# A change to a kernel

A Trainium2 kernel in raw Bass. Each change is traced through the code before it is run; then its result is given, and at the end why.

## The inputs

From the reference program:

~~~python
D_MODEL = 1024
BATCH = 1
SEQ = 1024
DEPTH = 2
DEC_BATCH = 1
DEC_SEQ = 32
PAST_LEN = 256
CHUNK = 64
N_MIXERS = 2
N_GDN_LAYERS = (DEPTH + 1) // 2
N_MLSTM_LAYERS = DEPTH // 2
GDN_HEADS = 8
GDN_DK = 128
GDN_DV = 128
GDN_KW = GDN_HEADS * GDN_DK
GDN_VW = GDN_HEADS * GDN_DV
GDN_QKV = 2 * GDN_KW + GDN_VW
GDN_IN = GDN_QKV + GDN_VW + 2 * GDN_HEADS
CONV_W = 4
DT_MIN = 1e-3
DT_MAX = 0.1
ML_HEADS = 8
ML_DK = 64
ML_DV = 128
ML_KW = ML_HEADS * ML_DK
ML_VW = ML_HEADS * ML_DV
ML_IN = 2 * ML_KW + 2 * ML_VW + 2 * ML_HEADS
FFN_HIDDEN = ((-(-8 * D_MODEL // 3)) + 255) // 256 * 256
RMS_EPS = 1e-6
L2_EPS = 1e-6
NEG = -1e30
kernel_name = "hybrid_gdn_mlstm_streaming_step"
_drawn_inputs = setup_inputs
def setup_inputs(seed: int = 0) -> dict:
    key = jax.random.key(seed)
    ks = jax.random.split(key, 24)
    f32 = jnp.float32
    NG, NM = N_GDN_LAYERS, N_MLSTM_LAYERS
    def nrm(k, shape, s):
        return s * jax.random.normal(k, shape, f32)
    dt = jnp.exp(jax.random.uniform(ks[10], (NG, GDN_HEADS), f32, math.log(DT_MIN), math.log(DT_MAX)))
    return {
        "x_prompt": nrm(ks[0], (BATCH, SEQ, D_MODEL), 1.0),
        "x_sample": nrm(ks[1], (DEC_BATCH, DEC_SEQ, D_MODEL), 1.0),
        "state_gdn_conv": nrm(ks[2], (NG, DEC_BATCH, CONV_W - 1, GDN_QKV), 1.0),
        "state_gdn_S": nrm(ks[3], (NG, DEC_BATCH, GDN_HEADS, GDN_DK, GDN_DV), 0.1),
        "state_mlstm_C": nrm(ks[4], (NM, DEC_BATCH, ML_HEADS, ML_DK, ML_DV), 0.3),
        "state_mlstm_n": nrm(ks[5], (NM, DEC_BATCH, ML_HEADS, ML_DK), 0.3),
        "state_mlstm_m": nrm(ks[6], (NM, DEC_BATCH, ML_HEADS), 1.0),
        "norm_mix": 1.0 + nrm(ks[7], (DEPTH, D_MODEL), 0.01),
        "gdn_w_in": nrm(ks[8], (NG, D_MODEL, GDN_IN), D_MODEL ** -0.5),
        "gdn_conv_w": nrm(ks[9], (NG, CONV_W, GDN_QKV), CONV_W ** -0.5),
        "gdn_a_log": jnp.log(jax.random.uniform(ks[11], (NG, GDN_HEADS), f32, 1.0, 16.0)),
        "gdn_dt_bias": dt + jnp.log(-jnp.expm1(-dt)),
        "gdn_norm": 1.0 + nrm(ks[12], (NG, GDN_DV), 0.01),
        "gdn_w_out": nrm(ks[13], (NG, GDN_VW, D_MODEL), GDN_VW ** -0.5),
        "ml_w_in": nrm(ks[14], (NM, D_MODEL, ML_IN), D_MODEL ** -0.5),
        "ml_b_i": nrm(ks[15], (NM, ML_HEADS), 0.1),
        "ml_b_f": 3.0 + nrm(ks[16], (NM, ML_HEADS), 0.5),
        "ml_norm": 1.0 + nrm(ks[17], (NM, ML_VW), 0.01),
        "ml_w_out": nrm(ks[18], (NM, ML_VW, D_MODEL), ML_VW ** -0.5),
        "norm_ffn": 1.0 + nrm(ks[19], (DEPTH, D_MODEL), 0.01),
        "ffn_w_gu": nrm(ks[20], (DEPTH, D_MODEL, 2 * FFN_HIDDEN), D_MODEL ** -0.5),
        "ffn_w_down": nrm(ks[21], (DEPTH, FFN_HIDDEN, D_MODEL), FFN_HIDDEN ** -0.5),
        "norm_final": 1.0 + nrm(ks[22], (D_MODEL,), 0.01),
    }
def setup_inputs(seed=0):
    import zlib
    import numpy as np
    out = dict(_drawn_inputs(seed))
    spreads = {}
    factors = {'gdn_norm': 5.902, 'ml_norm': 8.0, 'norm_ffn': 4.747, 'norm_final': 5.652}
    for name, (base, spread) in spreads.items():
        noise = np.random.default_rng([zlib.crc32(name.encode()), seed]).standard_normal(out[name].shape)
        drawn = base * np.exp(spread * noise) if base else spread * noise
        out[name] = __import__('jax').numpy.asarray(drawn.astype(out[name].dtype))
    for name, factor in factors.items():
        out[name] = (out[name] * factor).astype(out[name].dtype)
    return out
~~~

## The kernel

This version passes the check below. Parts that the changes do not touch are left out, as marked.

~~~python
import math
from contextlib import ExitStack
import concourse.bass as bass
from concourse import mybir
ALU = mybir.AluOpType
ACT = mybir.ActivationFunctionType
AX = mybir.AxisListType
F32 = mybir.dt.float32
F32R = mybir.dt.float32r
BF16 = mybir.dt.bfloat16
P = 128
PROMPT = 1024
SAMPLE = 32
TOK = PROMPT + SAMPLE
D = 1024
KB = D // P
NU = 3
UNIT = TOK // NU
HEADS = 8
DK, DV = 128, 128
MDK = 64
FFN = 2816
FB = FFN // P
# ... lines 24 to 30 left out
CU = CW // NU
LEVELS = 7
RMS_EPS = 1e-6
# ... lines 34 to 38 left out
def unit_cols(n):
    return slice(n * UNIT, (n + 1) * UNIT)
def semaphores(nc, ctx, tag, again=False):
    made = []
    def sem(name):
        if again:
            made.append(nc.alloc_semaphore(name=f"{tag}_{name}"))
            return made[-1]
        return ctx.enter_context(nc.semaphore(f"{tag}_{name}"))
# ... lines 48 to 53 left out
def split_product(pe, out, w_hi, w_lo, rhs_hi, rhs_lo, first, last):
    pe.matmul(out, w_hi, rhs_hi, start=first, stop=False)
    pe.matmul(out, w_hi, rhs_lo, start=False, stop=False)
    return pe.matmul(out, w_lo, rhs_hi, start=False, stop=last)
# ... lines 58 to 61 left out
class WeightStream:
    def __init__(self, nc, tk, ctx, sem, name, ring, stages=2):
        self.nc, self.ring, self.stages, self.one = nc, ring, stages, tk.one
        buf = lambda s, *a: ctx.enter_context(nc.sbuf_tensor(f"{name}_{s}", *a))
        self.stage = buf("stage", [P, stages, KB, P], F32)
        self.hi = buf("hi", [P, ring, KB, P], F32R)
        self.lo = buf("lo", [P, ring, KB, P], F32R)
        self.landed = [sem(f"w_landed{s}") for s in range(stages)]
        self.hi_done = sem("w_hi_done")
        self.split_done = sem("w_split_done")
        self.checked, self.act_checked = sem("w_checked"), sem("act_checked")
    def start(self, pool):
        pool.sem_inc(self.split_done, self.stages)
# ... lines 75 to 77 left out
    def load(self, sp, j, slot, src):
        self.wait_stage(sp, j)
        sp.dma_start(self.stage[:, slot], src).then_inc(self.landed[slot], 16)
    def split(self, pool, j, stage_slot, landed_count, ring_slot, halves=(0, 1)):
        nc = self.nc
        pool.wait_ge(self.landed[stage_slot], landed_count)
        for h in halves:
            part = slice(h * KB // 2, (h + 1) * KB // 2)
            st, hi, lo = (t[:, s, part] for t, s in ((self.stage, stage_slot), (self.hi, ring_slot), (self.lo, ring_slot)))
            one = self.one[:][:, :, None].to_broadcast([P, KB // 2, P])
            nc.gpsimd.tensor_tensor(hi, st, one, ALU.mult).then_inc(self.hi_done, 1)
            pool.wait_ge(self.hi_done, j * 2 + (h + 1))
# ... lines 90 to 92 left out
    def wait_ready(self, pe, j):
        pe.wait_ge(self.split_done, j + self.stages + 1)
class Norm:
    BY_POOL = 3
    HALVES = (slice(0, KB // 2), slice(KB // 2, KB))
    def __init__(self, nc, tk, sem, buf, gain, slots, r):
        self.nc, self.tk, self.gain, self.slots, self.r = nc, tk, gain, slots, r
        self.g = buf("g", [P, KB], F32)
        self.g_in = sem("gain_landed")
        self.sq_done, self.ss_done, self.ln_done, self.r_done = sem("sq_done"), sem("ss_done"), sem("ln_done"), sem("r_done")
        self.h_done, self.hi_done = sem("h_done"), sem("hi_done")
        self.lo_done, self.pool_lo_done = sem("lo_done"), sem("pool_lo_done")
    def slot(self, n):
        return self.slots[n % len(self.slots)]
    def sync(self, sp):
        sp.dma_start(self.g[:], self.gain.rearrange("(k p) -> p k", p=P), allow_slow_non_contiguous=True).then_inc(self.g_in, 16)
    def tensor(self, pe):
        half = KB // 2
        for n in range(NU):
            for k in range(KB):
                if k % half == 0:
                    pe.wait_ge(self.sq_done, 2 * n + k // half + 1)
                mm = pe.matmul(self.tk.ps[:, n, 0:UNIT], self.tk.ones[:], self.slot(n)[:, k], start=k == 0, stop=k == KB - 1)
            mm.then_inc(self.ss_done, 1)
    def wait_split(self, engine, n):
        engine.wait_ge(self.lo_done, n + 1)
        engine.wait_ge(self.pool_lo_done, n + 1)
    def scalar(self, act):
        nc, tk, r = self.nc, self.tk, self.r
        nc.scalar.preload_act_table_set("natural_log_exp_and_others")
        def square(n):
            if n >= len(self.slots):
                self.wait_split(act, n - len(self.slots))
            for half in self.HALVES:
                nc.scalar.activation(self.slot(n)[:, half], tk.x[:, half, unit_cols(n)],
                                     ACT.Square).then_inc(self.sq_done, 1)
        def root(n):
            act.wait_ge(self.ss_done, n + 1)
            nc.scalar.activation(r[:, n], tk.ps[:, n, 0:UNIT], ACT.Ln, bias=tk.eps[:, 0:1],
                                 scale=1.0 / D).then_inc(self.ln_done, 1)
            act.wait_ge(self.ln_done, n + 1)
            nc.scalar.activation(r[:, n], r[:, n], ACT.Exp, scale=-0.5).then_inc(self.r_done, 1)
        def high(n):
            for i, half in enumerate(self.HALVES):
                act.wait_ge(self.h_done, 2 * n + i + 1)
                nc.scalar.copy(tk.hi[:, half, unit_cols(n)], self.slot(n)[:, half]).then_inc(self.hi_done, 1)
# ... lines 139 to 150 left out
    def vector(self, dve):
        nc, tk = self.nc, self.tk
        def low(n):
            dve.wait_ge(self.hi_done, 2 * n + 2)
            cols, mine = unit_cols(n), slice(self.BY_POOL, KB)
            nc.vector.tensor_tensor(tk.lo[:, mine, cols], self.slot(n)[:, mine],
                                    tk.hi[:, mine, cols].bitcast(F32), ALU.subtract).then_inc(self.lo_done, 1)
        dve.wait_ge(self.g_in, 16)
        for n in range(NU):
            if n == len(self.slots):
                low(n - 1)
            dve.wait_ge(self.r_done, n + 1)
# ... lines 163 to 171 left out
    def gpsimd(self, pool, n):
        pool.wait_ge(self.hi_done, 2 * n + 1)
        cols, mine = unit_cols(n), slice(0, self.BY_POOL)
        self.nc.gpsimd.tensor_tensor(self.tk.lo[:, mine, cols], self.slot(n)[:, mine],
                                     self.tk.hi[:, mine, cols].bitcast(F32), ALU.subtract).then_inc(self.pool_lo_done, 1)
def norm_phase(nc, tk, gain, tag):
    with ExitStack() as ctx:
        sem = semaphores(nc, ctx, tag)
        buf = lambda s, *a: ctx.enter_context(nc.sbuf_tensor(f"{tag}_{s}", *a))
        norm = Norm(nc, tk, sem, buf, gain, [buf(f"slot{n}", [P, KB, UNIT], F32)[:] for n in range(NU)],
                    buf("r", [P, NU, UNIT], F32))
        spilled = sem("x_spilled")
        block = ctx.enter_context(nc.Block())
        @block.sync
        def _(sp):
            norm.sync(sp)
            sp.dma_start(tk.x_dram, tk.x[:]).then_inc(spilled, 16)
            sp.wait_ge(spilled, 16)
        @block.tensor
        def _(pe):
            norm.tensor(pe)
        @block.scalar
        def _(act):
            norm.scalar(act)
        @block.vector
        def _(dve):
            norm.vector(dve)
            norm.wait_split(dve, NU - 1)
        @block.gpsimd
# ... lines 201 to 326 stand in the diff
        sem = semaphores(nc, ctx, "load")
        buf = lambda s, *a: ctx.enter_context(nc.sbuf_tensor(f"load_{s}", *a))
        rows = buf("rows", [P, 3, D], F32)
        landed = [sem(f"rows_landed{s}") for s in range(3)]
        made, turned, copied = sem("constants_made"), sem("turned"), sem("copied")
        block = ctx.enter_context(nc.Block())
        def size(c):
            return P if c < TILES - 1 else SAMPLE
        @block.sync
        def _(sp):
            for c in range(TILES):
                if c >= 3:
                    sp.wait_ge(turned, 2 * (c - 2))
                src = x_prompt[0, c * P:(c + 1) * P] if c < TILES - 1 else x_sample[0]
                sp.dma_start(rows[0:size(c), c % 3], src).then_inc(landed[c % 3], 16)
        @block.gpsimd
        def _(pool):
# ... lines 344 to 349 left out
            step(nc.gpsimd.memset(tk.ones[:], 1.0))
            step(nc.gpsimd.memset(tk.eps[:], RMS_EPS))
# ... lines 352 to 384 left out
        def _(dve):
            for c in range(TILES):
                for half in range(2):
                    dve.wait_ge(turned, 2 * c + half + 1)
                    src = ps[:, (c % 2) * 2 + half].rearrange("p (k t) -> p k t", k=4)[:, :, 0:size(c)]
                    nc.vector.tensor_copy(x[:, half * 4:half * 4 + 4, c * P:c * P + size(c)], src).then_inc(copied, 1)
            dve.wait_ge(copied, 2 * TILES)
def store_phase(nc, tk, gain, y_prompt, y_sample):
    ps, x = tk.ps, tk.x
    H = KB // 2
    with ExitStack() as ctx:
        sem = semaphores(nc, ctx, "store")
        buf = lambda s, *a: ctx.enter_context(nc.sbuf_tensor(f"store_{s}", *a))
        g = buf("g", [P, KB], F32)
        sq = buf("sq", [P, 2, KB, UNIT], F32)
        r = buf("r", [P, TOK], F32)
        rows = buf("rows", [P, 2, D], F32)
        g_in, sq_done, ss_done, ln_done, r_done, y_done = (
            sem("gain_landed"), sem("sq_done"), sem("ss_done"), sem("ln_done"), sem("r_done"), sem("y_done"))
        turned, copied, stored = sem("turned"), [sem("copied_by_act"), sem("copied_by_dve")], [sem("stored0"), sem("stored1")]
        block = ctx.enter_context(nc.Block())
# ... lines 406 to 417 left out
        def _(sp):
            sp.dma_start(g[:], gain.rearrange("(k p) -> p k", p=P), allow_slow_non_contiguous=True).then_inc(g_in, 16)
# ... lines 420 to 427 left out
        def _(pe):
            def sums(n):
                for k in range(KB):
                    if k % H == 0:
                        pe.wait_ge(sq_done, 2 * n + k // H + 1)
                    mm = pe.matmul(ps[:, 4 + n, 0:UNIT], tk.ones[:], sq[:, n % 2, k], start=k == 0, stop=k == KB - 1)
                mm.then_inc(ss_done, 1)
# ... lines 435 to 447 left out
        def _(act):
            nc.scalar.preload_act_table_set("natural_log_exp_and_others")
            def square(n):
                if n >= 2:
                    act.wait_ge(ss_done, n - 1)
                for half in (slice(0, H), slice(H, KB)):
                    nc.scalar.activation(sq[:, n % 2, half], x[:, half, unit_cols(n)], ACT.Square).then_inc(sq_done, 1)
            def root(n):
                act.wait_ge(ss_done, n + 1)
                nc.scalar.activation(r[:, unit_cols(n)], ps[:, 4 + n, 0:UNIT], ACT.Ln, bias=tk.eps[:, 0:1],
                                     scale=1.0 / D).then_inc(ln_done, 1)
                act.wait_ge(ln_done, n + 1)
                nc.scalar.activation(r[:, unit_cols(n)], r[:, unit_cols(n)], ACT.Exp, scale=-0.5).then_inc(r_done, 1)
            square(0)
            square(1)
            root(0)
            square(2)
            root(1)
            root(2)
            turn_back(act, nc.scalar.copy, 0)
        @block.vector
        def _(dve):
            dve.wait_ge(g_in, 16)
            for n in range(NU):
                dve.wait_ge(r_done, n + 1)
                for k in range(KB):
                    op = nc.vector.scalar_tensor_tensor(out=x[:, k, unit_cols(n)], in0=x[:, k, unit_cols(n)],
                                                        scalar=g[:, k:k + 1], in1=r[:, unit_cols(n)],
# ... lines 476 to 547 stand in the diff
    U = B * NU
    w_in = a["gdn_w_in"][0].rearrange("(k p) f -> p k f", p=P)
    def fill(r, l, place):
        if r == BATCHES:
            return {"A": 1, "B": 1, "T": 7}[place] if l < 4 else 0
        return {"P": (8, 5, 5)[r], "A": 2, "B": 1}[place]
    taps = {}
    for ch, start in enumerate((LEVELS, 2 * LEVELS, 2 * LEVELS + 4)):
        for tap in range(TAPS):
            taps[divmod(start + tap, LEVELS)] = (ch, tap)
    SUMS = ((0, 1), (2, 3), (), (4,), (5,), (), ())
    SQUARES = ((2, 3), (), (4, 5), (), (), (), ())
    ROOTS = ((), (0,), (1,), (2, 3), (4,), (5,), ())
    SCALED = ((), (), (0,), (1,), (2, 3), (4,), (5,))
# ... lines 562 to 565 left out
    with ExitStack() as ctx:
        sem = semaphores(nc, ctx, "gdn", again=True)
        buf = lambda s, *a: ctx.enter_context(nc.sbuf_tensor(f"gdn_{s}", *a))
        ws = WeightStream(nc, tk, ctx, sem, "gdn", 2)
# ... lines 570 to 576 left out
        gain = buf("gain", [P, 1], F32)
# ... lines 578 to 583 left out
        sq = buf("sq", [P, 2, CU], F32)
# ... lines 585 to 599 left out
        def load(sp, t, ahead, b):
            ws.load(sp, t * B + (ahead * B + b), b % 2, w_in[:, :, bass.ds(t * P + (ahead * P + b * D), P)])
        pro = gdn_prologue(nc, tk, sem, buf, a, w_in, ws, gates, conv_w, hist, gain, raw, qkv, tail_rows,
                           conv[0:2 * HEADS].rearrange("p a c -> p (a c)"))
        unit_done, evacuated = sem("unit_done"), sem("evacuated")
        conv_steps, conv_done, silu_done, z_silu_done = (sem("conv_steps"), sem("conv_done"), sem("silu_done"),
                                                         sem("z_silu_done"))
        taps_taken, frames_taken, cols_taken = sem("taps_taken"), sem("frames_taken"), sem("cols_taken")
        sq_done, ss_done, ln_done, rs_done, unit_len = (sem("sq_done"), sem("ss_done"), sem("ln_done"),
# ... lines 609 to 619 left out
        block = ctx.enter_context(nc.Block())
        @block.sync
        def _(sp):
# ... lines 623 to 626 left out
            def store(t):
                sp.wait_ge(s_done, t * 9 + 9)
                sp.sem_inc(ws.checked, 1)
                sp.dma_start(a["p_S"][0, 0, t], state[:, 0]).then_inc(s_out, 16)
                sp.dma_start(a["s_S"][0, 0, t], state[:, 1]).then_inc(s_out, 16)
            def head(t, ahead):
# ... lines 633 to 637 left out
                if ahead >= 1:
                    sp.wait_ge(s_out, t * 32 + 64)
                    sp.sem_inc(ws.checked, 1)
# ... lines 641 to 658 left out
        def _(pool):
            pro.gpsimd(pool)
            pool.sem_inc(evacuated, 2)
            pool.sem_inc(s_out, 32)
# ... lines 663 to 692 left out
        def _(pe):
            def piece(t, n, only_third=None):
                u, k = n // KB, n % KB
                b, cols = u // NU, unit_cols(u % NU)
# ... lines 697 to 704 left out
            def sums(h, i):
                pe.wait_ge(sq_done, h * 6 + (i + 1))
                if i >= 4:
                    pe.wait_ge(ln_done, h * 6 + (i - 3))
                pe.matmul(ps[:, 2 + i % 4, 0:CU], tk.ones[:], sq[:, i % 2], start=True, stop=True).then_inc(ss_done, 1)
# ... lines 710 to 719 left out
            def prepare(t, r, pieces):
# ... lines 721 to 727 left out
                for bank, ch in ((3, 1), (4, 0)):
                    if r > 0 and bank == 4:
                        pe.wait_ge(z_done, t * 24 + 8 * r)
                    for i in range(BATCHES):
                        cols = tile_cols(3 * r + i)
# ... lines 733 to 844 left out
        def _(act):
# ... lines 846 to 865 left out
            def silu(h, ch):
# ... lines 867 to 874 left out
            def square(h, i):
                if i < 2:
                    act.wait_ge(silu_done, h * 3 + 2)
                else:
                    act.wait_ge(ss_done, h * 6 + (i - 1))
                nc.scalar.activation(sq[:, i % 2], conv[:, i // 3, i % 3 * CU:(i % 3 + 1) * CU],
                                     ACT.Square).then_inc(sq_done, 1)
            def root(h, i):
# ... lines 883 to 898 left out
            def o_root(t, n):
                act.wait_ge(oss_done, t * 3 + (n + 1))
                nc.scalar.activation(o_work[n], ps[:, 4 + n, 0:UNIT], ACT.Ln, bias=tk.eps[:, 0:1],
                                     scale=1.0 / DV).then_inc(oln_done, 1)
# ... lines 903 to 1005 left out
        def _(dve):
# ... lines 1007 to 1013 left out
            def convolve(h, ch, tap):
                src, slot = raw[:, ch % 2], ch % 2
# ... lines 1016 to 1032 left out
            def scale(h, i):
                cols = slice(i % 3 * CU, (i % 3 + 1) * CU)
# ... lines 1035 to 1099 left out
            def finish(t, n):
                dve.wait_ge(ors_done, t * 3 + (n + 1))
                cols = o[:, unit_cols(n)]
# ... lines 1103 to 1154 left out
    ps = tk.ps
# ... lines 1156 to 1164 left out
    H = HEADS
    def sync(sp):
        sp.dma_start(ws.stage[:, 1, :, 0:2 * H], w_in[:, :, 4 * D:4 * D + 2 * H]).then_inc(w_landed, 16)
        sp.dma_start(rows[0:R, 0], a["gdn_conv_w"][0].rearrange("f (r c) -> (f r) c", c=P)).then_inc(small_in, 16)
        sp.dma_start(rows[0:RH, 1], a["state_gdn_conv"][0, 0].rearrange("f (r c) -> (f r) c", c=P)).then_inc(small_in, 16)
        sp.dma_start(gain[:], a["gdn_norm"].rearrange("a p -> p a"), allow_slow_non_contiguous=True).then_inc(small_in, 16)
        sp.dma_start(rate[:], a["gdn_a_log"].to_broadcast([P, H])).then_inc(small_in, 16)
        sp.dma_start(dtb[:], a["gdn_dt_bias"].to_broadcast([P, H])).then_inc(small_in, 16)
# ... lines 1173 to 1211 left out
    def scalar(act):
        nc.scalar.preload_act_table_set("natural_log_exp_and_others")
        do(act, 5, tmp[:, 1], tmp[:, 1], ACT.Exp)
        do(act, 6, tmp[:, 1], tmp[:, 1], ACT.Ln, bias=tk.one[:, 0:1])
        do(act, 8, rate[:], rate[:], ACT.Exp)
        do(act, 11, tmp[:, 2], ab[:, :, H:2 * H], ACT.Exp, scale=-1.0)
# ... lines 1218 to 1270 left out
def mlstm_phase(nc, tk, a):
    ps = tk.ps
    B = 3
    U = B * NU
# ... lines 1275 to 1278 left out
    with ExitStack() as ctx:
        sem = semaphores(nc, ctx, "ml", again=True)
        buf = lambda s, *sh: ctx.enter_context(nc.sbuf_tensor(f"ml_{s}", *sh))
        ws = WeightStream(nc, tk, ctx, sem, "ml", 3, stages=3)
        gates = buf("gates", [P, NQ + 1, TILES, HEADS], F32)
        gain = buf("gain", [P, HEADS], F32)
# ... lines 1285 to 1291 left out
        sq = buf("sq", [P, 2, UNIT], F32)
# ... lines 1293 to 1301 left out
        def load(sp, t, ahead, b):
# ... lines 1303 to 1312 left out
        unit_done, evacuated = sem("unit_done"), sem("evacuated")
# ... lines 1314 to 1318 left out
        sq_done, ss_done, v_done, ln_done, rs_done = (sem("sq_done"), sem("ss_done"), sem("v_done"), sem("ln_done"),
# ... lines 1320 to 1322 left out
        block = ctx.enter_context(nc.Block())
# ... lines 1324 to 1383 left out
        def _(pe):
            def piece(t, n):
                u, third = n // 3, n % 3
                b, cols = u // NU, unit_cols(u % NU)
# ... lines 1388 to 1402 left out
            def prepare(t, r, pieces):
# ... lines 1404 to 1408 left out
                for i in range(BATCHES):
                    cols = slice((3 * r + i) * P, (3 * r + i + 1) * P)
# ... lines 1411 to 1446 left out
            def sums(t, n):
                pe.wait_ge(sq_done, t * 3 + (n + 1))
                if n == 0:
                    pe.wait_ge(num_done, t * 9 + 9)
                    pe.wait_ge(s_done, t * 9 + 9)
                if n == 2:
                    pe.wait_ge(v_done, t * 3 + 1)
                pe.matmul(ps[:, 6 + n % 2, 0:UNIT], tk.ones[:], sq[:, n % 2], start=True, stop=True).then_inc(ss_done, 1)
# ... lines 1455 to 1482 left out
        def _(act):
# ... lines 1484 to 1504 left out
            def prepare(t, r, pieces):
# ... lines 1506 to 1510 left out
                for i in range(BATCHES):
                    c = 3 * r + i
                    op = nc.scalar.activation(q_scale[:, i], ps[:, 2, i * P:(i + 1) * P], ACT.Exp,
                                              bias=hg[:, 4, c:c + 1], scale=-1.0)
# ... lines 1515 to 1534 left out
            def head(t, more):
# ... lines 1536 to 1556 left out
                nc.scalar.activation(den[:, 0:TOK], den[:, 0:TOK], ACT.Square,
                                     scale=math.sqrt(DV * RMS_EPS)).then_inc(den2_done, 1)
# ... lines 1559 to 1577 left out
        def _(dve):
# ... lines 1579 to 1622 left out
            def head(t, more):
# ... lines 1624 to 1650 left out
                for n in range(NU):
                    dve.wait_ge(rs_done, t * 3 + (n + 1))
                    cols = num[:, unit_cols(n)]
# ... lines 1654 to 1666 left out
def mlstm_prologue(nc, tk, sem, buf, a, w_in, ws, gates, gain, m_end, qkv, v_tok, ab_t, full_rows):
    ps = tk.ps
    H = HEADS
# ... lines 1670 to 1681 left out
    def sync(sp):
        sp.dma_start(ws.stage[:, 2, :, 0:2 * H], w_in[:, :, 3 * D:3 * D + 2 * H]).then_inc(w_landed, 16)
        sp.dma_start(gain[:], a["ml_norm"][0].rearrange("(h p) -> p h", p=P), allow_slow_non_contiguous=True).then_inc(small_in, 16)
        sp.dma_start(bias_i[:], a["ml_b_i"].to_broadcast([P, H])).then_inc(small_in, 16)
        sp.dma_start(bias_f[:], a["ml_b_f"].to_broadcast([P, H])).then_inc(small_in, 16)
        sp.dma_start(m_end[:, 1], a["state_mlstm_m"][0].to_broadcast([P, H])).then_inc(small_in, 16)
    def gpsimd(pool):
        ws.start(pool)
        nc.gpsimd.memset(ws.hi[:, 2].bitcast(F32), 0.0).then_inc(zeroed, 1)
        nc.gpsimd.memset(ws.lo[:, 2].bitcast(F32), 0.0).then_inc(zeroed, 1)
# ... lines 1692 to 1694 left out
        nc.gpsimd.tensor_tensor(ws.hi[:, 2, :, 0:2 * H], st,
                                tk.one[:][:, :, None].to_broadcast([P, KB, 2 * H]), ALU.mult).then_inc(w_hi, 1)
        pool.wait_ge(w_hi, 1)
        nc.gpsimd.tensor_tensor(ws.lo[:, 2, :, 0:2 * H], st, ws.hi[:, 2, :, 0:2 * H].bitcast(F32),
                                ALU.subtract).then_inc(w_split, 1)
# ... lines 1700 to 1706 left out
    def tensor(pe):
# ... lines 1708 to 1723 left out
        pe.matmul(ps[:, 5, 0:R], tk.ones[:], flat(lf[:]), start=True, stop=True).then_inc(step, 1)
# ... lines 1725 to 1736 left out
    def scalar(act):
        nc.scalar.preload_act_table_set("natural_log_exp_and_others")
        do(act, 6, e[:], e[:], ACT.Exp)
        do(act, 7, e[:], e[:], ACT.Ln, bias=tk.one[:, 0:1])
# ... lines 1741 to 1743 left out
    def vector(dve):
# ... lines 1745 to 1749 left out
        for n in range(NU):
            dve.wait_ge(ab_done, n + 1)
            cp(ab_t[:, unit_cols(n)], ps[0:2 * H, 4 + n, 0:UNIT]).then_inc(ab_copied, 1)
# ... lines 1753 to 1775 left out
        for c in range(TILES):
# ... lines 1777 to 1780 left out
            do(n, tt, m_next, last[:, c], end[:, c], ALU.add); n += 1
        assert n == 50
        do(50, tt, gates[:, 5], gates[:, 4], end[:], ALU.subtract)
        do(52, tt, gates[:, 3], gates[:, 0], end[:], ALU.subtract)
        do(54, tt, gates[:, 1], gates[:, 1], gates[:, 4], ALU.max)
        do(55, tt, gates[:, 2], gates[:, 1], b[:], ALU.add)
        do(56, ts, gates[:, 3], gates[:, 3], MDK ** -0.5, None, ALU.mult)
# ... lines 1788 to 1790 left out
    pro.vector, pro.w_split, pro.ab_done, pro.step = vector, w_split, ab_done, step
    return pro
def build_trunk(nc, a):
    with ExitStack() as ctx:
        buf = lambda s, *sh: ctx.enter_context(nc.sbuf_tensor(s, *sh))
        tk = Trunk()
        tk.ps = ctx.enter_context(nc.psum_tensor("ps", [P, 8, 512], F32))
        tk.x_dram = nc.dram_tensor("x_kept", (P, KB, TOK), F32).ap()
        tk.ones, tk.ident, tk.upto = buf("ones", [P, P], F32), buf("ident", [P, P], F32), buf("upto", [P, P], F32)
        tk.later_neg = buf("later_neg", [P, P], F32)
        tk.joins = buf("joins", [P, LEVELS, P], BF16)
        tk.eps, tk.one, tk.log_dk = buf("eps", [P, 1], F32), buf("one", [P, 1], F32), buf("log_dk", [P, 1], F32)
        tk.hi, tk.lo = buf("act_hi", [P, KB, TOK], F32R), buf("act_lo", [P, KB, TOK], F32R)
        tk.x = buf("x", [P, KB, TOK], F32)
# ... lines 1805 to 1816 stand in the diff
          "ml_b_i", "ml_b_f", "ml_norm", "ml_w_out", "norm_ffn", "ffn_w_gu", "ffn_w_down", "norm_final"]
OUTPUTS = [("y_prompt", (1, PROMPT, D)), ("y_sample", (1, SAMPLE, D)),
           ("p_conv", (1, 1, HIST, 3 * D)), ("p_S", (1, 1, HEADS, DK, DV)), ("p_C", (1, 1, HEADS, MDK, DV)),
           ("p_n", (1, 1, HEADS, MDK)), ("p_m", (1, 1, HEADS)),
           ("s_conv", (1, 1, HIST, 3 * D)), ("s_S", (1, 1, HEADS, DK, DV)), ("s_C", (1, 1, HEADS, MDK, DV)),
           ("s_n", (1, 1, HEADS, MDK)), ("s_m", (1, 1, HEADS))]
def kernel(**inputs):
    import numpy as np
    import concourse.bacc as bacc
    from concourse.bass_utils import run_bass_kernel_spmd
    nc = bacc.Bacc("TRN2", target_bir_lowering=False, num_devices=1)
    arrays, a = {}, {}
    for name in INPUTS:
        arrays[f"in_{name}"] = np.ascontiguousarray(inputs[name])
# ... lines 1831 to 1836 left out
~~~

## The check

Each version is built for the chip and then run in the instruction-level simulator with its race detector on. The run must end, and the outputs must be finite and agree with the reference within bounds. A version can fail by a data race, a semaphore race, a deadlock, NaN or inf, wrong values, a read of memory that it has not written, or a refusal by the build. The simulator fills memory that was never written with NaN and refuses most reads of bytes that still belong to an earlier tile.

## Change 1, to the kernel above

~~~diff
--- before.py
+++ after.py
@@ -201,126 +201,6 @@
         def _(pool):
             for n in range(NU):
                 norm.gpsimd(pool, n)
-def ffn_phase(nc, tk, gain, w_gu, w_down, tag):
-    TURN = FB // 2
-    B = 6
-    U = 4 * NU + NU * KB
-    ps, x = tk.ps, tk.x
-    with ExitStack() as ctx:
-        sem = semaphores(nc, ctx, tag)
-        buf = lambda s, *a: ctx.enter_context(nc.sbuf_tensor(f"{tag}_{s}", *a))
-        ws = WeightStream(nc, tk, ctx, sem, tag, B)
-        gu = w_gu.rearrange("(k p) f -> p k f", p=P)
-        dn = w_down.rearrange("(j p) (m c) -> p j m c", p=P, c=P)
-        def load(sp, t):
-            for b in range(4):
-                ws.load(sp, t * B + b, b % 2, gu[:, :, bass.ds(t * (2 * P) + (b // 2 * P + b % 2 * FFN), P)])
-            for j in range(2):
-                ws.load(sp, t * B + (4 + j), j, dn[:, t * 2 + j])
-        def split(pool, t, b):
-            ws.split(pool, t * B + b, b % 2, t * 48 + (b // 2 * 16 + 16), b)
-        silu = buf("silu", [P, NU, UNIT], F32)
-        hid = buf("hid", [P, NU, UNIT], F32)
-        hid_hi = buf("hid_hi", [P, 2, NU, UNIT], F32R)
-        hid_lo = buf("hid_lo", [P, 2, NU, UNIT], F32R)
-        slots = [buf(f"slot{n}", [P, KB, UNIT], F32)[:] for n in range(2)]
-        norm = Norm(nc, tk, sem, buf, gain, slots, silu)
-        unit_done = sem("unit_done")
-        silu_done = sem("silu_done")
-        hid_done = sem("hid_done")
-        hi_done = sem("hid_hi_done")
-        lo_done = sem("hid_lo_done")
-        added = sem("added")
-        DOWN = (6, 7, 1, 2)
-        block = ctx.enter_context(nc.Block())
-        @block.sync
-        def _(sp):
-            norm.sync(sp)
-            load(sp, 0)
-            with sp.Fori(1, TURN) as t:
-                load(sp, t)
-        @block.gpsimd
-        def _(pool):
-            ws.start(pool)
-            pool.sem_inc(unit_done, U)
-            pool.sem_inc(silu_done, NU)
-            pool.sem_inc(hid_done, NU)
-            pool.sem_inc(lo_done, NU)
-            pool.sem_inc(added, 4)
-            split(pool, 0, 0)
-            split(pool, 0, 1)
-            norm.gpsimd(pool, 0)
-            split(pool, 0, 2)
-            norm.gpsimd(pool, 1)
-            norm.gpsimd(pool, 2)
-            for b in range(3, B):
-                split(pool, 0, b)
-            with pool.Fori(1, TURN) as t:
-                for b in range(B):
-                    pool.wait_ge(unit_done, t * U + (NU * (b + 1) if b < 4 else U))
-                    split(pool, t, b)
-        @block.tensor
-        def _(pe):
-            norm.tensor(pe)
-            with pe.Fori(0, TURN) as t:
-                for b in range(4):
-                    ws.wait_ready(pe, t * B + b)
-                    for n in range(NU):
-                        pe.wait_ge(hid_done if b % 2 else silu_done, t * 6 + (b // 2 * NU + n + 1))
-                        if b == 0:
-                            norm.wait_split(pe, n)
-                        if b == 0 and n >= 1:
-                            pe.wait_ge(added, t * (NU * KB) + 4)
-                        out = ps[:, b % 2 * NU + n, 0:UNIT]
-                        for k in range(KB):
-                            mm = split_product(pe, out, ws.hi[:, b, k], ws.lo[:, b, k],
-                                               tk.hi[:, k, unit_cols(n)], tk.lo[:, k, unit_cols(n)],
-                                               k == 0, k == KB - 1)
-                        mm.then_inc(unit_done, 1)
-                ws.wait_ready(pe, t * B + 5)
-                for n in range(NU):
-                    pe.wait_ge(hi_done, t * 6 + (NU + n + 1))
-                    pe.wait_ge(lo_done, t * 6 + (2 * NU + n + 1))
-                    for m in range(KB):
-                        pe.wait_ge(added, t * (NU * KB) + (n * KB + m + 1))
-                        for j in range(2):
-                            mm = split_product(pe, ps[:, DOWN[m % 4], 0:UNIT],
-                                               ws.hi[:, 4 + j, m], ws.lo[:, 4 + j, m],
-                                               hid_hi[:, j, n], hid_lo[:, j, n], j == 0, j == 1)
-                        mm.then_inc(unit_done, 1)
-        @block.scalar
-        def _(act):
-            norm.scalar(act)
-            with act.Fori(0, TURN) as t:
-                for j in range(2):
-                    for n in range(NU):
-                        act.wait_ge(unit_done, t * U + (U + 6 * j + n + 1))
-                        act.wait_ge(hid_done, t * 6 + (j * NU + n + 1))
-                        nc.scalar.activation(silu[:, n], ps[:, n, 0:UNIT], ACT.Silu).then_inc(silu_done, 1)
-                    for n in range(NU):
-                        act.wait_ge(hid_done, t * 6 + (j * NU + NU + n + 1))
-                        act.wait_ge(unit_done, t * U + U)
-                        nc.scalar.copy(hid_hi[:, j, n], hid[:, n]).then_inc(hi_done, 1)
-        @block.vector
-        def _(dve):
-            norm.vector(dve)
-            with dve.Fori(0, TURN) as t:
-                for j in range(2):
-                    for n in range(NU):
-                        dve.wait_ge(unit_done, t * U + (U + 6 * j + NU + n + 1))
-                        dve.wait_ge(silu_done, t * 6 + (j * NU + NU + n + 1))
-                        dve.wait_ge(lo_done, t * 6 + (j * NU + n + 1))
-                        nc.vector.tensor_tensor(hid[:, n], silu[:, n], ps[:, NU + n, 0:UNIT],
-                                                ALU.mult).then_inc(hid_done, 1)
-                        dve.wait_ge(hi_done, t * 6 + (j * NU + n + 1))
-                        nc.vector.tensor_tensor(hid_lo[:, j, n], hid[:, n], hid_hi[:, j, n].bitcast(F32),
-                                                ALU.subtract).then_inc(lo_done, 1)
-                for n in range(NU):
-                    for m in range(KB):
-                        dve.wait_ge(unit_done, t * U + (U + 4 * NU + n * KB + m + 1))
-                        dve.wait_ge(added, t * (NU * KB) + 4)
-                        nc.vector.tensor_tensor(x[:, m, unit_cols(n)], x[:, m, unit_cols(n)],
-                                                ps[:, DOWN[m % 4], 0:UNIT], ALU.add).then_inc(added, 1)
 def load_phase(nc, tk, x_prompt, x_sample):
     ps, x = tk.ps, tk.x
     with ExitStack() as ctx:
@@ -476,72 +356,228 @@
                                                         op0=ALU.mult, op1=ALU.mult)
                 op.then_inc(y_done, 1)
             turn_back(dve, nc.vector.tensor_copy, 1)
-def out_phase(nc, tk, w_out, tag):
+def out_ffn_phase(nc, tk, w_out, gain, w_gu, w_down, tag):
+    TURN = FB // 2
+    B = 6
+    U = 4 * NU + NU * KB
+    H = KB // 2
     ps, x = tk.ps, tk.x
     with ExitStack() as ctx:
         sem = semaphores(nc, ctx, tag)
         buf = lambda s, *a: ctx.enter_context(nc.sbuf_tensor(f"{tag}_{s}", *a))
-        ws = WeightStream(nc, tk, ctx, sem, tag, 2)
-        x_in = sem("x_landed")
+        ws = WeightStream(nc, tk, ctx, sem, tag, KB)
+        w = w_out.rearrange("(k p) f -> p k f", p=P)
+        gu = w_gu.rearrange("(k p) f -> p k f", p=P)
+        dn = w_down.rearrange("(j p) (m c) -> p j m c", p=P, c=P)
+        def load(sp, t):
+            for b in range(4):
+                ws.load(sp, t * B + (KB + b), b % 2, gu[:, :, bass.ds(t * (2 * P) + (b // 2 * P + b % 2 * FFN), P)])
+            for j in range(2):
+                ws.load(sp, t * B + (KB + 4 + j), j, dn[:, t * 2 + j])
+        def split(pool, t, b):
+            ws.split(pool, t * B + (KB + b), b % 2, t * 48 + (64 + b // 2 * 16 + 16), b)
+        g = buf("g", [P, KB], F32)
+        r = buf("r", [P, NU, UNIT], F32)
+        work = buf("work", [P, 2 * NU, UNIT], F32)
+        silu, hid = work[:, 0:NU], work[:, NU:2 * NU]
+        sq, sq_sum = work[:, 0:H], work[:, H:H + 2]
+        hid_hi = buf("hid_hi", [P, 2, NU, UNIT], F32R)
+        hid_lo = buf("hid_lo", [P, 2, NU, UNIT], F32R)
+        g_in, x_in = sem("gain_landed"), [sem(f"x_landed{n}") for n in range(NU)]
+        o_hi_done, o_lo_done = sem("o_hi_done"), sem("o_lo_done")
+        out_done, out_added = sem("out_done"), sem("out_added")
+        x_hi_done, x_lo_done = sem("x_hi_done"), sem("x_lo_done")
+        sq_done, sq_summed, ss_done, ln_done, r_done = (sem("sq_done"), sem("sq_summed"), sem("ss_done"),
+                                                        sem("ln_done"), sem("r_done"))
         unit_done = sem("unit_done")
+        gate_done, silu_done, silu_r_done = sem("gate_done"), sem("silu_done"), sem("silu_r_done")
+        hid_done, hi_done, lo_done = sem("hid_done"), sem("hid_hi_done"), sem("hid_lo_done")
         added = sem("added")
-        hi_done, lo_done = sem("o_hi_done"), sem("o_lo_done")
-        w = w_out.rearrange("(k p) f -> p k f", p=P)
+        DOWN = (6, 7, 1, 2)
         block = ctx.enter_context(nc.Block())
         @block.sync
         def _(sp):
-            def load(t):
-                for b in range(2):
-                    ws.load(sp, t * 2 + b, b, w[:, :, bass.ds(t * (2 * P) + b * P, P)])
-            load(0)
-            sp.wait_ge(lo_done, NU)
-            sp.dma_start(x[:], tk.x_dram).then_inc(x_in, 16)
-            with sp.Fori(1, KB // 2) as t:
-                load(t)
+            sp.dma_start(g[:], gain.rearrange("(k p) -> p k", p=P), allow_slow_non_contiguous=True).then_inc(g_in, 16)
+            for m in range(2):
+                ws.load(sp, m, m, w[:, :, m * P:(m + 1) * P])
+            for n in range(NU):
+                sp.wait_ge(o_lo_done, n + 1)
+                sp.dma_start(x[:, :, unit_cols(n)], tk.x_dram[:, :, unit_cols(n)]).then_inc(x_in[n], 16)
+            for m in range(2, KB):
+                ws.load(sp, m, m % 2, w[:, :, m * P:(m + 1) * P])
+            load(sp, 0)
+            with sp.Fori(1, TURN) as t:
+                load(sp, t)
         @block.gpsimd
         def _(pool):
             ws.start(pool)
-            pool.sem_inc(unit_done, 6)
-            pool.sem_inc(added, 6)
-            with pool.Fori(0, KB // 2) as t:
-                for b in range(2):
-                    pool.wait_ge(unit_done, t * 6 + (3 * b + 3))
-                    ws.split(pool, t * 2 + b, b, t * 16 + 16, b)
-        @block.scalar
-        def _(act):
-            for n in range(NU):
-                nc.scalar.copy(tk.hi[:, :, unit_cols(n)], x[:, :, unit_cols(n)]).then_inc(hi_done, 1)
+            pool.sem_inc(unit_done, U)
+            pool.sem_inc(gate_done, NU)
+            pool.sem_inc(hid_done, NU)
+            pool.sem_inc(lo_done, NU)
+            pool.sem_inc(added, 4)
+            for m in range(KB):
+                ws.split(pool, m, m % 2, m // 2 * 16 + 16, m)
+            for b in range(B):
+                pool.wait_ge(out_done, 2 * KB + b + 1)
+                split(pool, 0, b)
+            with pool.Fori(1, TURN) as t:
+                for b in range(B):
+                    pool.wait_ge(unit_done, t * U + (NU * (b + 1) if b < 4 else U))
+                    split(pool, t, b)
         @block.tensor
         def _(pe):
+            def out_tile(n, m):
+                i = n * KB + m
+                if n == 0:
+                    ws.wait_ready(pe, m)
+                if i >= B:
+                    pe.wait_ge(out_added, i - B + 1)
+                for k in range(KB):
+                    mm = split_product(pe, ps[:, i % B, 0:UNIT], ws.hi[:, m, k], ws.lo[:, m, k],
+                                       tk.hi[:, k, unit_cols(n)], tk.lo[:, k, unit_cols(n)], k == 0, k == KB - 1)
+                mm.then_inc(out_done, 1)
+            def sums(n):
+                pe.wait_ge(sq_summed, 2 * n + 2)
+                if n == 2:
+                    pe.wait_ge(ln_done, 1)
+                for h in range(2):
+                    mm = pe.matmul(ps[:, 6 + n % 2, 0:UNIT], tk.ones[:], sq_sum[:, h], start=h == 0, stop=h == 1)
+                mm.then_inc(ss_done, 1)
             def turn(t, first):
-                for b in range(2):
-                    ws.wait_ready(pe, t * 2 + b)
+                for b in range(4):
+                    ws.wait_ready(pe, t * B + (KB + b))
                     for n in range(NU):
-                        pe.wait_ge(added, t * 6 + (3 * b + n + 1))
+                        pe.wait_ge(hid_done if b % 2 else gate_done, t * 6 + (b // 2 * NU + n + 1))
                         if first and b == 0:
-                            pe.wait_ge(lo_done, n + 1)
+                            pe.wait_ge(x_lo_done, KB * (n + 1))
+                            pe.wait_ge(out_added, NU * KB)
+                        if b == 0 and n >= 1:
+                            pe.wait_ge(added, t * (NU * KB) + 4)
+                        out = ps[:, b % 2 * NU + n, 0:UNIT]
                         for k in range(KB):
-                            mm = split_product(pe, ps[:, 3 * b + n, 0:UNIT], ws.hi[:, b, k], ws.lo[:, b, k],
+                            mm = split_product(pe, out, ws.hi[:, b, k], ws.lo[:, b, k],
                                                tk.hi[:, k, unit_cols(n)], tk.lo[:, k, unit_cols(n)],
                                                k == 0, k == KB - 1)
                         mm.then_inc(unit_done, 1)
+                    if first and b == 0:
+                        sums(2)
+                ws.wait_ready(pe, t * B + (KB + 5))
+                for n in range(NU):
+                    pe.wait_ge(hi_done, t * 6 + (NU + n + 1))
+                    pe.wait_ge(lo_done, t * 6 + (2 * NU + n + 1))
+                    for m in range(KB):
+                        if first and n == 0 and m < 2:
+                            pe.wait_ge(ln_done, NU)
+                        pe.wait_ge(added, t * (NU * KB) + (n * KB + m + 1))
+                        for j in range(2):
+                            mm = split_product(pe, ps[:, DOWN[m % 4], 0:UNIT],
+                                               ws.hi[:, 4 + j, m], ws.lo[:, 4 + j, m],
+                                               hid_hi[:, j, n], hid_lo[:, j, n], j == 0, j == 1)
+                        mm.then_inc(unit_done, 1)
+            for n in range(NU):
+                pe.wait_ge(o_lo_done, n + 1)
+                for m in range(KB):
+                    out_tile(n, m)
+                    if n >= 1 and m == 5:
+                        sums(n - 1)
             turn(0, True)
-            with pe.Fori(1, KB // 2) as t:
+            with pe.Fori(1, TURN) as t:
                 turn(t, False)
+        @block.scalar
+        def _(act):
+            def split_high(n):
+                act.wait_ge(out_added, KB * (n + 1))
+                if n == 0:
+                    act.wait_ge(g_in, 16)
+                for m in range(KB):
+                    nc.scalar.mul(tk.hi[:, m, unit_cols(n)], x[:, m, unit_cols(n)], g[:, m:m + 1]).then_inc(x_hi_done, 1)
+            def square(n):
+                for h in range(2):
+                    if n or h:
+                        act.wait_ge(sq_summed, 2 * n + h)
+                    nc.scalar.activation(sq, x[:, h * H:(h + 1) * H, unit_cols(n)], ACT.Square).then_inc(sq_done, 1)
+            def root(n):
+                act.wait_ge(ss_done, n + 1)
+                nc.scalar.activation(r[:, n], ps[:, 6 + n % 2, 0:UNIT], ACT.Ln, bias=tk.eps[:, 0:1],
+                                     scale=1.0 / D).then_inc(ln_done, 1)
+                act.wait_ge(ln_done, n + 1)
+                nc.scalar.activation(r[:, n], r[:, n], ACT.Exp, scale=-0.5).then_inc(r_done, 1)
+            nc.scalar.preload_act_table_set("natural_log_exp_and_others")
+            for n in range(NU):
+                nc.scalar.copy(tk.hi[:, :, unit_cols(n)], x[:, :, unit_cols(n)]).then_inc(o_hi_done, 1)
+            for n in range(NU):
+                split_high(n)
+                square(n)
+                root(n)
+            with act.Fori(0, TURN) as t:
+                for j in range(2):
+                    for n in range(NU):
+                        act.wait_ge(gate_done, t * 6 + (j * NU + NU + n + 1))
+                        nc.scalar.activation(silu[:, n], silu[:, n], ACT.Silu).then_inc(silu_done, 1)
+                    for n in range(NU):
+                        act.wait_ge(hid_done, t * 6 + (j * NU + NU + n + 1))
+                        act.wait_ge(unit_done, t * U + U)
+                        nc.scalar.copy(hid_hi[:, j, n], hid[:, n]).then_inc(hi_done, 1)
         @block.vector
         def _(dve):
+            def out_add(n, m):
+                dve.wait_ge(x_in[n], 16)
+                dve.wait_ge(out_done, n * KB + m + 1)
+                nc.vector.tensor_tensor(x[:, m, unit_cols(n)], x[:, m, unit_cols(n)],
+                                        ps[:, (n * KB + m) % B, 0:UNIT], ALU.add).then_inc(out_added, 1)
+            def split_low(n, m):
+                dve.wait_ge(x_hi_done, n * KB + m + 1)
+                nc.vector.scalar_tensor_tensor(out=tk.lo[:, m, unit_cols(n)], in0=x[:, m, unit_cols(n)],
+                                               scalar=g[:, m:m + 1], in1=tk.hi[:, m, unit_cols(n)].bitcast(F32),
+                                               op0=ALU.mult, op1=ALU.subtract).then_inc(x_lo_done, 1)
+            def sum_blocks(n, h):
+                dve.wait_ge(sq_done, 2 * n + h + 1)
+                if n:
+                    dve.wait_ge(ss_done, n)
+                nc.vector.tensor_reduce(sq_sum[:, h], sq.rearrange("p k t -> p t k"), op=ALU.add,
+                                        axis=AX.X).then_inc(sq_summed, 1)
             for n in range(NU):
-                dve.wait_ge(hi_done, n + 1)
+                dve.wait_ge(o_hi_done, n + 1)
                 nc.vector.tensor_tensor(tk.lo[:, :, unit_cols(n)], x[:, :, unit_cols(n)],
-                                        tk.hi[:, :, unit_cols(n)].bitcast(F32), ALU.subtract).then_inc(lo_done, 1)
-            dve.wait_ge(x_in, 16)
-            with dve.Fori(0, KB // 2) as t:
-                for b in range(2):
+                                        tk.hi[:, :, unit_cols(n)].bitcast(F32), ALU.subtract).then_inc(o_lo_done, 1)
+            dve.wait_ge(g_in, 16)
+            for n in range(NU):
+                for m in range(KB):
+                    out_add(n, m)
+                    if n:
+                        for i in ((0, 1), (2, 3), (4, 5), (6, 7))[m] if m < 4 else ():
+                            split_low(n - 1, i)
+                        if m in (3, 4):
+                            sum_blocks(n - 1, m - 3)
+            for i in range(KB):
+                split_low(2, i)
+            for h in range(2):
+                sum_blocks(2, h)
+            dve.wait_ge(r_done, NU)
+            with dve.Fori(0, TURN) as t:
+                for j in range(2):
                     for n in range(NU):
-                        dve.wait_ge(unit_done, t * 6 + (6 + 3 * b + n + 1))
-                        cols = x[:, bass.ds(t * 2 + b, 1), unit_cols(n)].rearrange("p a t -> p (a t)")
-                        nc.vector.tensor_tensor(cols, cols, ps[:, 3 * b + n, 0:UNIT],
-                                                ALU.add).then_inc(added, 1)
+                        dve.wait_ge(unit_done, t * U + (U + 6 * j + n + 1))
+                        dve.wait_ge(hid_done, t * 6 + (j * NU + n + 1))
+                        nc.vector.tensor_tensor(silu[:, n], ps[:, n, 0:UNIT], r[:, n], ALU.mult).then_inc(gate_done, 1)
+                    for n in range(NU):
+                        dve.wait_ge(silu_done, t * 6 + (j * NU + n + 1))
+                        nc.vector.tensor_tensor(silu[:, n], silu[:, n], r[:, n], ALU.mult).then_inc(silu_r_done, 1)
+                        dve.wait_ge(unit_done, t * U + (U + 6 * j + NU + n + 1))
+                        dve.wait_ge(silu_r_done, t * 6 + (j * NU + n + 1))
+                        dve.wait_ge(lo_done, t * 6 + (j * NU + n + 1))
+                        nc.vector.tensor_tensor(hid[:, n], silu[:, n], ps[:, NU + n, 0:UNIT],
+                                                ALU.mult).then_inc(hid_done, 1)
+                        dve.wait_ge(hi_done, t * 6 + (j * NU + n + 1))
+                        nc.vector.tensor_tensor(hid_lo[:, j, n], hid[:, n], hid_hi[:, j, n].bitcast(F32),
+                                                ALU.subtract).then_inc(lo_done, 1)
+                for n in range(NU):
+                    for m in range(KB):
+                        dve.wait_ge(unit_done, t * U + (U + 4 * NU + n * KB + m + 1))
+                        dve.wait_ge(added, t * (NU * KB) + 4)
+                        nc.vector.tensor_tensor(x[:, m, unit_cols(n)], x[:, m, unit_cols(n)],
+                                                ps[:, DOWN[m % 4], 0:UNIT], ALU.add).then_inc(added, 1)
 def gdn_phase(nc, tk, a):
     ps = tk.ps
     B = 4
@@ -1805,12 +1841,10 @@
         load_phase(nc, tk, a["x_prompt"], a["x_sample"])
         norm_phase(nc, tk, a["norm_mix"][0], "norm0")
         gdn_phase(nc, tk, a)
-        out_phase(nc, tk, a["gdn_w_out"][0], "gdn_out")
-        ffn_phase(nc, tk, a["norm_ffn"][0], a["ffn_w_gu"][0], a["ffn_w_down"][0], "ffn0")
+        out_ffn_phase(nc, tk, a["gdn_w_out"][0], a["norm_ffn"][0], a["ffn_w_gu"][0], a["ffn_w_down"][0], "ffn0")
         norm_phase(nc, tk, a["norm_mix"][1], "norm2")
         mlstm_phase(nc, tk, a)
-        out_phase(nc, tk, a["ml_w_out"][0], "ml_out")
-        ffn_phase(nc, tk, a["norm_ffn"][1], a["ffn_w_gu"][1], a["ffn_w_down"][1], "ffn1")
+        out_ffn_phase(nc, tk, a["ml_w_out"][0], a["norm_ffn"][1], a["ffn_w_gu"][1], a["ffn_w_down"][1], "ffn1")
         store_phase(nc, tk, a["norm_final"], a["y_prompt"], a["y_sample"])
 INPUTS = ["x_prompt", "x_sample", "state_gdn_conv", "state_gdn_S", "state_mlstm_C", "state_mlstm_n", "state_mlstm_m",
           "norm_mix", "gdn_w_in", "gdn_conv_w", "gdn_a_log", "gdn_dt_bias", "gdn_norm", "gdn_w_out", "ml_w_in",
~~~

### Trace

1. Hunks in order.
 - Hunk 1 deletes `ffn_phase`: its `Norm`, two `slot` buffers, `silu`, `hid` and a ring of 6.
 - Hunk 2 turns `out_phase` into `out_ffn_phase`. It has a ring of 8 and new buffers `g`, `r`, `work` (aliased by `silu`/`hid` and by `sq`/`sq_sum`), `hid_hi` and `hid_lo`. Out tiles use banks 0-5, the norm sums use 6 and 7, and FFN tiles use 0-5 plus `DOWN` = 6, 7, 1, 2. About 29 semaphores are made.
 - Hunk 3 replaces both pairs of calls in `build_trunk`.

2. Space per partition.
 - Old FFN: stage 8192, ring 6*8192 = 49152, silu and hid 8448, hid_hi/lo 16896, slots 22528, g 32. Sum 105248.
 - New: 8192 + 65536 + 32 + 4224 (`r`) + 8448 (`work`) + 16896 = 103328.
 - The new phase is smaller than the one that fitted. 29 semaphores in a scoped context are below the 256 on the core, of which some are reserved.

3. Weight stream counts.
 - Out units are j = 0..7 on stage slot m%2, so each slot receives 4 loads, or 64. `m // 2 * 16 + 16` gives 16,16,32,32,48,48,64,64.
 - FFN unit j = t*6+8+b is even when b is even, so the slots keep alternating. `t * 48 + (64 + b // 2 * 16 + 16)` gives 80, 96, 112 at t=0 and 128 first at t=1. Three loads per slot per turn make 48.
 - `pool.wait_ge(self.hi_done, j * 2 + (h + 1))` needs consecutive j: 0..7, 8..13, 14.. holds.
 - The body of `wait_stage` is left out; it is called with the same consecutive j.

4. Ring reuse. Does Pool overwrite slot b while an out tile reads it? The last reader is `out_tile(2, b)`, i = 16+b, raising `out_done` to 17+b. Pool waits for `2 * KB + b + 1` = 17+b, and the Trainium skill's TensorE page says matmuls complete in program order. In the loop at t=1, b=0 waits for 36+3, the third gate unit of turn 0, and b=4,5 wait for 72, the end of turn 0. Closed.

5. The reload of x. The buffer first holds the mixer output. ACT copies columns n to `tk.hi`, DVE subtracts into `tk.lo` and raises `o_lo_done`, and only then does SP load those columns. Each load has its own `x_in[n]`, so no completion counts mix. `out_add` waits for 16. `tk.x_dram` was written in `norm_phase`, where SP waited for `spilled`. For the reload SP's later loads wait only for `o_lo_done` 3, and DVE produces all three before any out add, so the reload does not starve out tile (0,2).

6. Out tiles by hand.
 - i=0..5 take banks 0..5. i=6 waits `out_added` 1, which freed bank 0. i=8 waits 3. i=23, bank 5, waits 18, the add of tile 17, also bank 5.
 - `split_high(n)` overwrites all of `tk.hi` in columns n. It waits `out_added` 8(n+1), so every tile of n has been completed and added. `split_low` follows `x_hi_done`, hence also after those reads, and its read of x follows the adds through the same chain.

7. Can the three-engine interleave stall?
 - ACT does `split_high(0)`, `square(0)`, `root(0)`. `root(0)` needs `ss_done` 1, which PE issues after tile 13. Tile 13 needs `out_added` 8.
 - `sums(0)` needs `sq_summed` 2. DVE issues `sum_blocks(0,1)` after `out_add(1,4)`, tile 12, which is already issued by PE. The block needs `sq_done` 2, which needs `sq_summed` 1 from `sum_blocks(0,0)` at m=3.
 - For n=1, `split_high(1)` needs `out_added` 16. DVE then sits at `split_low(1,0)` after tile 16's add; ACT provides `x_hi_done` 9. `sum_blocks(1,0)` waits `ss_done` 1. `sums(1)` follows tile 21 while DVE needs at most tile 20.
 - For n=2, `sum_blocks(2,0)` waits `ss_done` 2. `root(2)` waits `ss_done` 3, raised inside turn 0 after the b=0 units, which need `x_lo_done` 24 and `out_added` 24. DVE has issued both before its `sum_blocks(2,*)`. No cycle.

8. `sq` and `sq_sum`. ACT's rewrite at (n,h) waits `sq_summed` 2n+h, exactly the reductions before it. DVE's rewrite of `sq_sum` for n waits `ss_done` n, the matmuls that read it. The reduce input is [P,352,4] over X with output [P,352], all fp32 SBUF, legal. The two matmuls with `ones` give the total over 1024 features on every partition.

9. Aliasing in `work`. `silu` covers slots 0-2, `hid` 3-5, `sq` 0-3, `sq_sum` 4-5. Could the first gate product overwrite a live square? `dve.wait_ge(r_done, NU)` follows ACT's `ss_done` 3, which follows `sums(2)`, which waited `sq_summed` 6. All readers are finished.

10. Banks 6 and 7. `sums(2)` reuses bank 6 after `ln_done` 1, the read of `root(0)`. The first down tiles in 6 and 7 wait `ln_done` 3. Bank 1 at m=2: `hi_done` 4 means ACT has passed the silus of j=1, each of which waited `gate_done` up to 9, so the gate reads of banks 1 and 2 are complete. ACT in these FFN turns reads no PSUM. No collision.

11. FFN counts.
 - `gate_done` starts at 3. PE b=0 waits 1..3, b=2 waits 4..6 (reads of j=0). At t=1 b=0 waits 7..9 (reads of j=1). Last turn t=10 waits 61..63 against 3+60.
 - ACT's silu waits 4..6 for j=0, the products just written. `silu_done` and `silu_r_done` start at 0 and are waited as 1..3, then 4..6.
 - The gate product overwrites `silu[:, n]` after `hid_done` n+1 (initial 3), then 4.. for j=1, so the previous `hid` read is over. `hid` is rewritten after `lo_done` of the previous half.
 - `hid_hi` is rewritten after `unit_done` t*36+36, all earlier down products; `hid_lo` follows `hi_done`.
 - `added` starts at 4. Down index q waits q+1, the add of q-4 in the same bank; at t=1, b=0, n=1 waits 28, all 24 adds.

12. Could Pool's initial increments race with the engines' own? `gate_done`, `hid_done`, `lo_done`, `unit_done` and `added` are raised by Pool before its first split. The first PE, DVE or ACT increment of any of them depends on `ws.wait_ready(pe, 8)`, thus on a later Pool instruction. Ordered.

13. Scheduling of silus and copies. DVE makes all three gate products first, so ACT's three silus can all finish before DVE blocks on `hi_done`. ACT's copy n then follows `hid_done`. PE supplies the up tiles b=1 without needing a new result from either. No hang.

14. Arithmetic. With r one value per token, (x·g)·W·r equals the normalised product. Gate is multiplied by r before Silu; the result by r again, then by the raw up tile. `tk.lo` is x*g minus the rounded `tk.hi`, so the split keeps its precision. `nc.scalar.mul` with `g[:, m:m + 1]` is a per-partition scale, which the Trainium skill's ScalarE page allows for the engine. `scalar_tensor_tensor` has the form used in `store_phase`.

15. Weighing. No fault was found. The riskiest new access is the gate product into `silu`, which shares bytes with `sq`; `dve.wait_ge(r_done, NU)` closes it. Next is the down tile into banks 6 and 7, closed by `pe.wait_ge(ln_done, NU)`. Remaining doubt lies in the left-out `wait_stage` lines and builder acceptance of the new operands. The forecast is a pass.

Verdict before the run: it passes the check (chance of passing: 89 in 100).

### Result

The version passed the check. It also gave the right result on a Trainium2 chip.

## Why change 1 passed

A near version failed with a semaphore race:

~~~text
SemaphoreRace: DVE (I-6536) waits for semaphore $123 ffn0_x_landed >= 16, which can be met by SP (I-4395) (incremented it to 16) and also by SP (I-4399) (incremented it to 48): on hardware the wait may pass after either.
~~~

From that version to this one:

~~~diff
--- before.py
+++ after.py
@@ -384,5 +384,5 @@
         hid_hi = buf("hid_hi", [P, 2, NU, UNIT], F32R)
         hid_lo = buf("hid_lo", [P, 2, NU, UNIT], F32R)
-        g_in, x_in = sem("gain_landed"), sem("x_landed")
+        g_in, x_in = sem("gain_landed"), [sem(f"x_landed{n}") for n in range(NU)]
         o_hi_done, o_lo_done = sem("o_hi_done"), sem("o_lo_done")
         out_done, out_added = sem("out_done"), sem("out_added")
@@ -403,5 +403,5 @@
             for n in range(NU):
                 sp.wait_ge(o_lo_done, n + 1)
-                sp.dma_start(x[:, :, unit_cols(n)], tk.x_dram[:, :, unit_cols(n)]).then_inc(x_in, 16)
+                sp.dma_start(x[:, :, unit_cols(n)], tk.x_dram[:, :, unit_cols(n)]).then_inc(x_in[n], 16)
             for m in range(2, KB):
                 ws.load(sp, m, m % 2, w[:, :, m * P:(m + 1) * P])
@@ -523,5 +523,5 @@
         def _(dve):
             def out_add(n, m):
-                dve.wait_ge(x_in, 16 * (n + 1))
+                dve.wait_ge(x_in[n], 16)
                 dve.wait_ge(out_done, n * KB + m + 1)
                 nc.vector.tensor_tensor(x[:, m, unit_cols(n)], x[:, m, unit_cols(n)],
~~~

The place most easily broken is the return of x. SP loads the three column groups in turn, and `sp.wait_ge(o_lo_done, n + 1)` waits for DVE's subtraction, never for an earlier load. Several loads can therefore be in flight together.

The near version counted all three on one `x_in` and waited `dve.wait_ge(x_in, 16 * (n + 1))`. Its message names the wait for 16, which SP I-4395 can meet (to 16) and SP I-4399 also (to 48). I-4395 is likely the load of n = 0 and I-4399 that of n = 2. The Trainium skill's DMA page gives the deciding rule: up to 16 engines complete a DMA independently, so two DMAs in flight on one semaphore can reach 16 before either has fully landed. `out_add(0, 0)` could then add to bytes of x still in transit.

Here each load has its own semaphore, `x_in[n]`, raised once by 16 and waited as `dve.wait_ge(x_in[n], 16)`, so only the full landing of that group meets the wait. The removed `out_phase` needed one semaphore because it loaded x by one DMA.

The other new risks are closed too: `dve.wait_ge(r_done, NU)` protects the squares that share bytes with `silu`, and `pe.wait_ge(ln_done, NU)` protects banks 6 and 7.

The trace in hindsight. The forecast was right. Step 5 decided it: it saw that each load has "its own `x_in[n]`, so no completion counts mix", which is exactly what the near version lacked. It did not spell out that the three loads can overlap.

Recounted: 103328 bytes against 105248, 29 semaphores, `out_done` 17+b, stage counts 80, 96, 112 and then 128, and `gate_done` 61..63 against 63 all hold.

Step 3 rested on the left-out body of `wait_stage`. The passes in the simulator and on the chip settle that doubt for this build, along with step 15's doubt about the new operands.

To carry over. When one reload is split into several DMAs that can be in flight together, check that each load that is waited for before all have landed has its own semaphore, since a threshold of 16 per load on a shared count does not show which load has landed.
